# A change to a kernel

A Trainium2 kernel in Tile. Each change is traced through the code before it is run; then its result is given, and at the end why.

## The inputs

From the reference program:

~~~python
D_MODEL = 1024
BATCH = 1
SEQ = 512
DEPTH = 1
PLE_DIM = 256
MLA_HEADS = 8
MLA_NOPE_DIM = 64
MLA_ROPE_DIM = 32
MLA_V_DIM = 64
Q_LORA_RANK = 384
KV_LORA_RANK = 256
SB_HEADS = 8
SB_HEAD_DIM = 64
MLA_WIDTH = MLA_HEADS * MLA_V_DIM
SB_WIDTH = SB_HEADS * SB_HEAD_DIM
MIX_WIDTH = MLA_WIDTH + SB_WIDTH
IN_SPLITS = (Q_LORA_RANK,
             Q_LORA_RANK + KV_LORA_RANK,
             Q_LORA_RANK + KV_LORA_RANK + MLA_ROPE_DIM,
             Q_LORA_RANK + KV_LORA_RANK + MLA_ROPE_DIM + SB_WIDTH,
             Q_LORA_RANK + KV_LORA_RANK + MLA_ROPE_DIM + 2 * SB_WIDTH)
IN_COLS = Q_LORA_RANK + KV_LORA_RANK + MLA_ROPE_DIM + 3 * SB_WIDTH
ROPE_THETA = 10000.0
Q_BLOCK = 128
N_EXPERTS = 32
TOP_K = 4
D_FF = 1024
SWIGLU_LIMIT = 7.0
SWIGLU_ALPHA = 1.702
EXPERT_BLOCK = 128
RMS_EPS = 1e-6
MAX_POS_OFFSET = 4096
kernel_name = "hybrid_mla_stickbreak_moe_ple"
_drawn_inputs = setup_inputs
def setup_inputs(seed: int = 0) -> dict:
    key = jax.random.key(seed)
    ks = jax.random.split(key, 24)
    def nrm(k, shape, scale):
        return jax.random.normal(k, shape, jnp.float32) * scale
    def gain(k, shape):
        return 1.0 + 0.05 * jax.random.normal(k, shape, jnp.float32)
    offsets = jax.random.randint(ks[2], (BATCH, 1), 0, MAX_POS_OFFSET, dtype=jnp.int32)
    positions = offsets + jnp.arange(SEQ, dtype=jnp.int32)[None, :]
    return {
        'x': nrm(ks[0], (BATCH, SEQ, D_MODEL), 1.0),
        'p': nrm(ks[1], (DEPTH, BATCH, SEQ, PLE_DIM), 1.0),
        'positions': positions,
        'w_in': nrm(ks[3], (DEPTH, D_MODEL, IN_COLS), D_MODEL ** -0.5),
        'g_attn': gain(ks[4], (DEPTH, D_MODEL)),
        'g_cq': gain(ks[5], (DEPTH, Q_LORA_RANK)),
        'w_uq': nrm(ks[6], (DEPTH, Q_LORA_RANK, MLA_HEADS * (MLA_NOPE_DIM + MLA_ROPE_DIM)), Q_LORA_RANK ** -0.5),
        'g_ckv': gain(ks[7], (DEPTH, KV_LORA_RANK)),
        'w_ukv': nrm(ks[8], (DEPTH, KV_LORA_RANK, MLA_HEADS * (MLA_NOPE_DIM + MLA_V_DIM)), KV_LORA_RANK ** -0.5),
        'g_out_mla': gain(ks[9], (DEPTH, MLA_WIDTH)),
        'g_out_sb': gain(ks[10], (DEPTH, SB_WIDTH)),
        'w_o': nrm(ks[11], (DEPTH, MIX_WIDTH, D_MODEL), MIX_WIDTH ** -0.5),
        'g_moe': gain(ks[12], (DEPTH, D_MODEL)),
        'w_router': nrm(ks[13], (DEPTH, D_MODEL, N_EXPERTS), D_MODEL ** -0.5),
        'b_router': nrm(ks[14], (DEPTH, N_EXPERTS), 0.01),
        'w_gu': nrm(ks[15], (DEPTH, N_EXPERTS, D_MODEL, 2 * D_FF), D_MODEL ** -0.5),
        'b_gu': nrm(ks[16], (DEPTH, N_EXPERTS, 2 * D_FF), 0.01),
        'w_dn': nrm(ks[17], (DEPTH, N_EXPERTS, D_FF, D_MODEL), D_FF ** -0.5),
        'b_dn': nrm(ks[18], (DEPTH, N_EXPERTS, D_MODEL), 0.01),
        'g_ple': gain(ks[19], (DEPTH, D_MODEL)),
        'w_ple_gate': nrm(ks[20], (DEPTH, D_MODEL, D_MODEL), D_MODEL ** -0.5),
        'w_ple_proj': nrm(ks[21], (DEPTH, PLE_DIM, D_MODEL), PLE_DIM ** -0.5),
        'g_final': gain(ks[22], (D_MODEL,)),
    }
def setup_inputs(seed=0):
    import zlib
    import numpy as np
    out = dict(_drawn_inputs(seed))
    spreads = {}
    factors = {'b_router': 2.859, 'b_gu': 8.0, 'b_dn': 8.0, 'g_ple': 8.0}
    for name, (base, spread) in spreads.items():
        noise = np.random.default_rng([zlib.crc32(name.encode()), seed]).standard_normal(out[name].shape)
        drawn = base * np.exp(spread * noise) if base else spread * noise
        out[name] = __import__('jax').numpy.asarray(drawn.astype(out[name].dtype))
    for name, factor in factors.items():
        out[name] = (out[name] * factor).astype(out[name].dtype)
    return out
~~~

## The kernel

This version passes the check below. Parts that the changes do not touch are left out, as marked.

~~~python
import math
from contextlib import ExitStack
import concourse.bass as bass
import concourse.tile as tile
from concourse import mybir
from concourse.bass import ds
from concourse._compat import with_exitstack
F32 = mybir.dt.float32
F16 = mybir.dt.float16
BF16 = mybir.dt.bfloat16
I32 = mybir.dt.int32
U32 = mybir.dt.uint32
AF = mybir.ActivationFunctionType
OP = mybir.AluOpType
AX = mybir.AxisListType
PSUM = bass.MemoryType.PSUM
P = 128
D = 1024
SEQ = 512
NT = SEQ // P
KD = D // P
NE = 32
TOPK = 4
EPS = 1e-6
# ... lines 25 to 35 left out
def hybrid_layer(ctx: ExitStack, tc: tile.TileContext, x, p, positions, w_in, g_attn, g_cq, w_uq, g_ckv,
                 w_ukv, g_out_mla, g_out_sb, w_o, g_moe, w_router, b_router, w_gu, b_gu, w_dn, b_dn,
                 g_ple, w_ple_gate, w_ple_proj, g_final, out):
    nc = tc.nc
    V, A, G, PE, SY = nc.vector, nc.scalar, nc.gpsimd, nc.tensor, nc.sync
    def bc(ap, n):
        return ap.to_broadcast(n)
# ... lines 43 to 46 left out
    cst = ctx.enter_context(tc.tile_pool(name="cst", bufs=1))
    rawp = ctx.enter_context(tc.tile_pool(name="rawp", bufs=2))
    hlp = ctx.enter_context(tc.tile_pool(name="hlp", bufs=2))
    small = ctx.enter_context(tc.tile_pool(name="small", bufs=2))
    raw2 = ctx.enter_context(tc.tile_pool(name="raw2", bufs=2, reuse_waits="tile"))
    hl2 = ctx.enter_context(tc.tile_pool(name="hl2", bufs=1, reuse_waits="tile"))
    s8p = ctx.enter_context(tc.tile_pool(name="s8p", bufs=2, reuse_waits="tile"))
# ... lines 54 to 56 left out
    ap_ = att.enter_context(tc.tile_pool(name="att", bufs=1, reuse_waits="tile"))
    po = att.enter_context(tc.tile_pool(name="po", bufs=2, space=PSUM, reuse_waits="tile"))
    pz = att.enter_context(tc.tile_pool(name="pz", bufs=2, space=PSUM, reuse_waits="tile"))
    pm = att.enter_context(tc.tile_pool(name="pm", bufs=2, space=PSUM, reuse_waits="tile"))
    def tmp32():
        return ap_.tile([P, 512], F32, name="t32", tag="t32", bufs=6)
    def load(name, ap, kk, n, eng=None, pool=None):
        r = (pool or rawp).tile([P, 4096], F32, name="raw", tag="raw")
        v = r[:, :kk * n].rearrange("p (k n) -> p k n", k=kk)
        if ap is not None:
            (eng or SY).dma_start(v, ap)
        return v
    def split_pieces(v, n):
        t = hlp.tile([P, 2, 4096], F16, name="whl", tag="raw")
        hv, lv = (t[:, q].rearrange("p (k n) -> p k n", k=v.shape[1]) for q in range(2))
        w = v.shape[2] // n
        for m in range(n):
            q = slice(m * w, (m + 1) * w)
# ... lines 75 to 80 stand in the diff
        hv, lv = (t[:, q, :kk * n].rearrange("p (k n) -> p k n", k=kk) for q in range(2))
        if scales is None:
            for k in range(0, kk, -(-kk // 2)):
                q = slice(k, min(kk, k + -(-kk // 2)))
                A.activation(hv[:, q], v[:, q], AF.Copy, scale=SW)
                V.scalar_tensor_tensor(lv[:, q], v[:, q], SW, hv[:, q], op0=OP.mult, op1=OP.subtract)
        else:
            for k in range(kk):
                A.activation(hv[:, k], v[:, k], AF.Copy, scale=scales[:, k:k + 1])
                V.scalar_tensor_tensor(lv[:, k], v[:, k], scales[:, k:k + 1], hv[:, k], op0=OP.mult,
                                       op1=OP.subtract)
        return hv, lv
    def kview(ap):
        return ap.rearrange("(k p) f -> p k f", p=P)
    acc = cst.tile([P, NT, D], F32, name="acc")
    xv = x.rearrange("(i p) d -> p i d", p=P)
    for i in range(NT):
        SY.dma_start(acc[:, i], xv[:, i])
    wiv = kview(w_in)
    r_qs = load("qs", None, KD, 512)
    for m in range(4):
        SY.dma_start(r_qs[:, :, m * P:(m + 1) * P], wiv[:, :, 672 + m * P:672 + (m + 1) * P])
    posi = ap_.tile([NT, 2 * P], I32, name="posi", tag="t16h", bufs=T16)[:, :P]
    A.dma_start(posi, positions[0].rearrange("(i p) -> i p", p=P))
    t_ = tmp32()
    rows, jp, posr = t_[:48, :P], t_[:, P:2 * P], t_[:NT, 2 * P:3 * P]
    r0 = 0
    gcol = {}
    for name, g in (("attn", g_attn), ("cq", g_cq), ("ckv", g_ckv), ("om", g_out_mla), ("os", g_out_sb),
                    ("moe", g_moe), ("ple", g_ple)):
        n = g.shape[1] // P
        A.dma_start(rows[r0:r0 + n], g[0].rearrange("(k p) -> k p", p=P))
        gcol[name] = (r0, n)
        r0 += n
    G.iota(jp, pattern=[[1, P]], base=0, channel_multiplier=-1, allow_small_or_imprecise_dtypes=True)
    identf = cst.tile([P, P], F32, name="identf")
    V.tensor_scalar(identf, jp, 0.0, None, op0=OP.is_equal)
    ident = cst.tile([P, P], F16, name="ident")
    V.tensor_copy(ident, identf)
    identb = ap_.tile([P, P], BF16, name="identb")
    V.tensor_copy(identb, identf)
    cmask = ap_.tile([P, P], BF16, name="cmask")
    V.tensor_scalar(cmask, jp, 0.0, NEG, op0=OP.is_gt, op1=OP.mult)
    smask = ap_.tile([P, P], BF16, name="smask")
    V.tensor_scalar(smask, jp, 0.0, NEG, op0=OP.is_le, op1=OP.mult)
# ... lines 126 to 131 left out
    before = cst.tile([P, P], F16, name="before")
    V.tensor_scalar(before, jp, 0.0, None, op0=OP.is_gt)
    slots = cst.tile([P, P], F16, name="slots")
    G.iota(slots, pattern=[[1, P]], base=-SHIFT, channel_multiplier=0, allow_small_or_imprecise_dtypes=True)
    slotf = cst.tile([P, P], F32, name="slotf")
    G.iota(slotf, pattern=[[1, P]], base=0, channel_multiplier=0, allow_small_or_imprecise_dtypes=True)
    pcol = cst.tile([P, 1], F32, name="pcol")
    G.iota(pcol, pattern=[[0, 1]], base=0, channel_multiplier=1, allow_small_or_imprecise_dtypes=True)
    mhalf = cst.tile([P, 8], F32, name="mhalf")
# ... lines 141 to 146 left out
    def rstd_of(ss, n, mul=1.0, name="rs"):
# ... lines 148 to 155 left out
        A.activation(hi, src, AF.Copy, scale=scale)
        V.scalar_tensor_tensor(lo, src, scale, hi, op0=OP.mult, op1=OP.subtract)
    def mm3(ps, ah, al, bh, bl, first, last):
        PE.matmul(ps, ah, bh, start=first, stop=False, skip_group_check=True)
        PE.matmul(ps, ah, bl, start=False, stop=False, skip_group_check=True)
        PE.matmul(ps, al, bh, start=False, stop=last, skip_group_check=True)
    def mmp(name="mm"):
        return pm.tile([P, 512], F32, name=name, tag="mm")
    def ptp():
        return mmp("tp")
# ... lines 166 to 169 left out
    gw = cst.tile([P, 48], F32, name="gw")
# ... lines 171 to 185 left out
    V.tensor_scalar(nrd, nrd, -MAGIC, None, op0=OP.add)
    c1 = 6.28125
    c2 = float(np.float32(np.floor((2 * math.pi - c1) * 2 ** 21) / 2 ** 21))
    c3 = 2 * math.pi - c1 - c2
    for c in (c1, c2, c3):
        V.scalar_tensor_tensor(ang, nrd, -c, ang, op0=OP.mult, op1=OP.add)
    V.tensor_scalar(ang, ang, math.pi, -math.pi, op0=OP.min, op1=OP.max)
    sin_t = ap_.tile([P, NT, 16], F32, name="sin_t")
    A.activation(sin_t, ang, AF.Sin)
    V.scalar_tensor_tensor(ang, ang, -1.0, ang, op0=OP.mult, op1=OP.max)
    V.tensor_scalar(ang, ang, -1.0, math.pi / 2, op0=OP.mult, op1=OP.add)
    cos_t = ap_.tile([P, NT, 16], F32, name="cos_t")
    sin_i = A.activation(cos_t, ang, AF.Sin)
    junk = cst.tile([P, D], BF16, name="junk")
    epsc = cst.tile([P, 1], F32, name="epsc")
    V.memset(epsc, EPS)
    xs2 = [s8p.tile([P, 2, D], F32, name="xs", tag="s8") for _ in range(2)]
    xs = [xs2[i // 2][:, i % 2] for i in range(NT)]
    for i in range(NT):
        ss = small.tile([P, 1], F32, name="ss", bufs=4)
        A.activation(junk, acc[:, i], AF.Square, accum_out=ss)
        sq_ = A.activation(ss, ss, AF.Sqrt, scale=1.0 / D, bias=epsc)
        r = small.tile([P, 1], F32, name="rx", bufs=4)
        V.reciprocal(r, ss)
        V.tensor_scalar(xs[i], acc[:, i], r, None, op0=OP.mult)
    pl_ = A.preload_act_table_set("natural_log_exp_and_others")
# ... lines 212 to 214 left out
    t_ = raw2.tile([P, 2, KD, SEQ], F16, name="uT", tag="raw")
    uTh, uTl = t_[:, 0], t_[:, 1]
    for k in range(KD):
        ps = mmp("xtp")
        for i in range(NT):
            PE.transpose(ps[:, i * P:(i + 1) * P], xs[i][:, k * P:(k + 1) * P], identf)
        hl(uTh[:, k], uTl[:, k], ps, gc("attn")[:, k:k + 1])
    sqh = s8p.tile([P, 8, SEQ], F16, name="sqh", tag="s8")
    sql = s8p.tile([P, 8, SEQ], F16, name="sql", tag="s8")
    def sb_unit(w, off, m, scale):
        ps = mmp()
        for k in range(KD):
            mm3(ps, w[0][:, k, m * P:(m + 1) * P], w[1][:, k, m * P:(m + 1) * P], uTh[:, k], uTl[:, k],
                k == 0, k == KD - 1)
        hl(sqh[:, off + m], sql[:, off + m], ps, scale / S)
    def tok_proj(ps, ah, al, w, c0, c1):
# ... lines 231 to 236 stand in the diff
    vsh, vsl, cqh, cql = t_[:, :4], t_[:, 4:8], t_[:, 8:11], t_[:, 11:14]
    def vs_unit(i, w):
        ps = mmp()
        tok_proj(ps, tk(uTh, i), tk(uTl, i), w, 0, 512)
        hl(vsh[:, i], vsl[:, i], ps, SX / S)
    ckh = ap_.tile([P, 2, SEQ], F16, name="ckh", tag="m2", bufs=2)
    ckl = ap_.tile([P, 2, SEQ], F16, name="ckl", tag="m2", bufs=2)
    kr = ap_.tile([P, NT, 32], F32, name="kr")
    cs3 = ap_.tile([P, 3, 384], F32, name="cs", tag="cs")
# ... lines 246 to 252 stand in the diff
        A.activation(cs[:, :n], ps[:, :n], AF.Copy, scale=1.0 / S)
        A.activation(junk[:, :n], ps[:, :n], AF.Square, scale=1.0 / S, accum_out=ss)
        r = rstd_of(ss, n)
        V.tensor_scalar(cs[:, :n], cs[:, :n], r, None, op0=OP.mult)
        if nr:
            V.tensor_scalar(kr[:, i], ps[:, n:n + nr], 1.0 / S, None, op0=OP.mult)
            rope(kr[:, i:i + 1], i, 1)
        def rest():
            tp = ptp()
# ... lines 262 to 268 stand in the diff
        t = small.tile([P, 2, 8, 16], F32, name="rt", tag="rt", bufs=1)
        x1, x2 = x12[:, :, :16], x12[:, :, 16:]
        t1, t2 = t[:, 0, :h], t[:, 1, :h]
        V.tensor_tensor(t1, x2, sb, op=OP.mult)
        V.tensor_tensor(t2, x1, sb, op=OP.mult)
        V.tensor_tensor(x1, x1, cb, op=OP.mult)
        V.tensor_tensor(x2, x2, cb, op=OP.mult)
        V.tensor_tensor(x1, x1, t1, op=OP.subtract)
        V.tensor_tensor(x2, x2, t2, op=OP.add)
    wrt = ap_.tile([P, KD, NE], F32, name="wrt")
    SY.dma_start(wrt, kview(w_router[0]))
    brt = ap_.tile([P, NE], F32, name="brt")
    SY.dma_start(brt, b_router.to_broadcast([P, NE]))
    rmoe = ap_.tile([P, NT], F32, name="rmoe")
# ... lines 283 to 285 left out
    btab = rm.tile([64, 2 * D], F16, name="btab")
    uhl = []
# ... lines 288 to 291 left out
    def router_w():
        V.tensor_scalar(erow, slotf[:96, :NE].rearrange("p (o e) -> p o e", o=1).to_broadcast([96, 3, NE]), -1.0, 31.0,
                        op0=OP.mult, op1=OP.add)
        V.tensor_scalar(erow[:, :, 0:1], erow[:, :, 0:1], 200000.0, None, op0=OP.add)
        V.tensor_scalar(erow[:, :, 1:2], erow[:, :, 1:2], 100000.0, None, op0=OP.add)
        t96 = tmp32()[:96, :96]
        V.tensor_tensor(t96, erow.rearrange("p a e -> p (a e)"), identf[:96, :96], op=OP.mult)
        V.tensor_reduce(ecol, t96, axis=AX.X, op=OP.add)
        V.memset(permbd, 0.0)
        V.tensor_tensor(st256, identf[:64, 0:2], identf[:64, 32:34], op=OP.add)
        V.tensor_scalar(st256, st256, SW, None, op0=OP.mult)
        V.tensor_tensor(wrt, wrt, gc("moe").rearrange("p (k o) -> p k o", o=1).to_broadcast([P, KD, NE]), op=OP.mult)
        V.tensor_scalar(brt, brt, SX, None, op0=OP.mult)
    def bias_l():
        later["bgr"] = load("bgu", None, 1, 2 * D)[:, 0]
        for q in range(2):
            SY.dma_start(later["bgr"][q * 32:(q + 1) * 32], b_gu)
    def bias_w():
        b = later["bgr"]
        for c in range(0, 2 * D, 512):
            t = ap_.tile([P, 512], F16, name="bth", tag="t16h", bufs=T16)[32:64]
# ... lines 313 to 318 stand in the diff
    kT = {}
    def head_transposes(t, th, tl):
        for g in range(2):
            ps = ptp()
            for h in range(4):
                PE.transpose(ps[:96, h * P:(h + 1) * P], t[:, g * 4 + h], identf)
            hl(th[:, g * 4:(g + 1) * 4], tl[:, g * 4:(g + 1) * 4],
               ps[:96].rearrange("p (h t) -> p h t", h=4), SX)
    def kv_unit(i):
        if i == 0:
            t_ = raw2.tile([P, 2, 8, SEQ], F16, name="kT", tag="raw")
            kT[0], kT[1] = t_[:, 0], t_[:, 1]
        t = ap_.tile([P, 8, 96], F32, name="kt", tag="qkt", bufs=2)
# ... lines 332 to 338 stand in the diff
            vl = vml[:, i, hg * 256:(hg + 1) * 256].rearrange("p (h c) -> p h c", h=4)
            hl(vh, vl, v[:, :, 64:], SX / S)
        later["k", i] = lambda: head_transposes(t, tk(kT[0][:96], i), tk(kT[1][:96], i))
    t_ = hl2.tile([P, 2, 8, SEQ], F16, name="qT", tag="raw")
    qT = [t_[:, 0], t_[:, 1]]
    def q_unit(i):
# ... lines 345 to 351 stand in the diff
        later["q", i] = lambda: head_transposes(t, tk(qT[0][:96], i), tk(qT[1][:96], i))
    def tmp16():
        return (ap_.tile([P, 512], F16, name="t16h", tag="t16h", bufs=T16),
                ap_.tile([P, 512], F16, name="t16l", tag="t16l", bufs=T16))
    def sb_stages(i, hs, o):
        w = len(hs) * (i + 1) * P
        q_ = slice(i * P, (i + 1) * P)
        st = {}
        def blk(t, n, j):
            c = (n * (i + 1) + j) * P
            return t[:, c:c + P]
        def scores():
            z = pz.tile([P, 512], F32, name="z", tag="z")
            first = True
            for n, h in enumerate(hs):
                pp = slice((h % 2) * 64, (h % 2) * 64 + 64)
                for j in range(i + 1):
                    k_ = slice(j * P, (j + 1) * P)
                    mm3(blk(z, n, j), sqh[pp, 4 + h // 2, k_], sql[pp, 4 + h // 2, k_], sqh[pp, h // 2, q_],
                        sql[pp, h // 2, q_], first, False)
                    first = False
                PE.matmul(blk(z, n, i), identb, smask, start=False, stop=True, skip_group_check=True)
            st["z"] = z
        def soft():
            t = tmp32()[:, :w]
            zz = st["z"][:, :w]
            A.activation(t, zz, AF.Abs)
            A.activation(t, t, AF.Exp, scale=-1.0)
            A.activation(t, t, AF.Ln, bias=1.0)
            V.scalar_tensor_tensor(t, zz, 0.0, t, op0=OP.max, op1=OP.add)
            sh, sl = tmp16()
            V.tensor_copy(sh[:, :w], t)
            V.tensor_tensor(sl[:, :w], t, sh[:, :w], op=OP.subtract)
            st["s"] = sh, sl
        def sums():
            for n in range(len(hs)):
                for j in range(i + 1):
                    for jj in range(j, i + 1):
                        for s_ in st["s"]:
                            PE.matmul(blk(st["z"], n, j), ntri if jj == j else nones, blk(s_, n, jj), start=False,
                                      stop=jj == i, skip_group_check=True)
        def probs():
            t = tmp32()[:, :w]
            A.activation(t, st["z"][:, :w], AF.Exp)
            ah, al = tmp16()
# ... lines 397 to 399 left out
        def pv():
            ah, al = st["a"]
# ... lines 402 to 407 left out
    def mla_stages(i, hs, o, rsum):
        n = (i + 1) * P
        w = len(hs) * n
        st = {}
        def scores():
            qh, ql = (tk(t_, i) for t_ in qT)
            ps = pz.tile([P, 512], F32, name="s", tag="s")
            for m, h in enumerate(hs):
                r = ps[:, m * n:(m + 1) * n]
                mm3(r, qh[:96, h], ql[:96, h], kT[0][:96, h, :n], kT[1][:96, h, :n], True, False)
                PE.matmul(r[:, n - P:], identb, cmask, start=False, stop=True, skip_group_check=True)
            st["s"] = ps
        def soft():
            ps = st["s"]
            mx = small.tile([P, 4], F32, name="mx", bufs=4)
# ... lines 423 to 425 left out
            pt = tmp32()
            for m, h in enumerate(hs):
                A.activation(pt[:, m * n:(m + 1) * n], ps[:, m * n:(m + 1) * n], AF.Exp, scale=sc,
                             bias=mx[:, m:m + 1], accum_out=rsum()[:, h:h + 1])
            st["p"] = pt
        def transposes():
            for c in range(0, w, P):
                PE.transpose(st["s"][:, c:c + P], st["p"][:, c:c + P], identf)
        def parts():
            st["h"] = tmp16()
            hl(st["h"][0][:, :w], st["h"][1][:, :w], st["s"][:, :w], 1024.0)
        def pv():
            ph, pl = st["h"]
            for m, h in enumerate(hs):
                for j in range(i + 1):
                    c = m * n + j * P
                    mm3(o()[:, h], ph[:, c:c + P], pl[:, c:c + P], vmh[:, j, h * 64:(h + 1) * 64],
                        vml[:, j, h * 64:(h + 1) * 64], j == 0, j == i)
        return scores, soft, transposes, parts, pv
    def units(i):
        g = {3: 1, 2: 1, 1: 2, 0: 4}[i]
        if g > 1:
            return [list(range(a + b, a + b + 2 * g, 2)) for b in range(0, 8, 2 * g) for a in range(2)]
        return [[h] for h in range(8)]
    mT = {}
# ... lines 451 to 459 stand in the diff
            acco[i, g] = po.tile([P, 8, 64], F32, name="o%d" % g, tag="o")
        return acco[i, g]
    def rsum_of(i):
        if i not in rs_t:
            rs_t[i] = small.tile([P, 8], F32, name="rsum", bufs=3)
        return rs_t[i]
    def group_out(i, g):
        ps = acco.pop((i, g))
        o = ap_.tile([P, 512], F32, name="o", tag="qkt", bufs=2)
        if g == 0:
            rsum = rs_t.pop(i)
            rr = small.tile([P, 8], F32, name="rr")
            V.tensor_scalar(rsum, rsum, 1024.0 * SX, None, op0=OP.mult)
            V.reciprocal(rr, rsum)
            V.tensor_tensor(o.rearrange("p (h d) -> p h d", h=8), ps,
                            rr.rearrange("p (h o) -> p h o", o=1).to_broadcast([P, 8, 64]), op=OP.mult)
        else:
            A.activation(o, ps.rearrange("p h d -> p (h d)"), AF.Copy, scale=1.0 / (1024.0 * SX))
        ss = small.tile([P, 1], F32, name="sso", bufs=4)
        A.activation(junk[:, :512], o, AF.Square, accum_out=ss)
        r = rstd_of(ss, 512)
        V.tensor_scalar(o, o, r, None, op0=OP.mult)
        def rest():
            if i not in mT:
                mT[i] = (ap_.tile([P, KD, P], F16, name="mTh", tag="m2", bufs=2),
                         ap_.tile([P, KD, P], F16, name="mTl", tag="m2", bufs=2))
            tp = ptp()
            for k in range(4):
                PE.transpose(tp[:, k * P:(k + 1) * P], o[:, k * P:(k + 1) * P], identf)
            hl(mT[i][0][:, g * 4:(g + 1) * 4], mT[i][1][:, g * 4:(g + 1) * 4],
               tp.rearrange("p (k t) -> p k t", k=4), SX)
# ... lines 491 to 521 stand in the diff
        i8 = small.tile([P, 8], U32, name="i8v")
        V.max(t8, lg)
        V.max_index(i8, t8, lg)
        idf = small.tile([P, 4], F32, name="idf")
        V.tensor_copy(idf, i8[:, :4])
        eq = small.tile([P, 4, 2 * NE], F32, name="eq", tag="rt", bufs=1)[:, :, :NE]
        V.tensor_tensor(eq, slotf[:, :NE].rearrange("p (o e) -> p o e", o=1).to_broadcast([P, 4, NE]),
                        idf.rearrange("p (k o) -> p k o", o=1).to_broadcast([P, 4, NE]), op=OP.is_equal)
        with nc.allow_low_precision(reason="zeros and one 1"):
            V.tensor_reduce(M16[:, i], eq.rearrange("p k e -> p e k"), axis=AX.X, op=OP.add)
        for ii in range(NT - 1, i - 1, -1):
            PE.matmul(ps[:, NE:2 * NE], before if ii == i else onesm, M16[:, ii], start=ii == NT - 1, stop=ii == i)
        V.scalar_tensor_tensor(posf[:, i], M16[:, i], -float(SHIFT), ps[:, NE:2 * NE], op0=OP.mult, op1=OP.add)
        def gates():
            nmx = small.tile([P, 1], F32, name="nmx")
            V.tensor_scalar(nmx, t8[:, 0:1], -1.0 / SX, None, op0=OP.mult)
            ex = small.tile([P, NE], F32, name="ex")
            A.activation(ex, lg, AF.Exp, scale=1.0 / SX, bias=nmx)
            V.tensor_tensor(ex, ex, M16[:, i], op=OP.mult)
            gs = small.tile([P, 1], F32, name="gs")
            V.tensor_reduce(gs, ex, axis=AX.X, op=OP.add)
            V.reciprocal(gs, gs)
            V.tensor_scalar(gs, gs, SX, None, op0=OP.mult)
            hl(X3[:, i, 0], X3[:, i, 1], ex, gs)
        return gates
    def u_parts(i, q):
        c = slice(q * 512, (q + 1) * 512)
# ... lines 549 to 571 stand in the diff
            gu, dn = w_gu[reg], w_dn[reg]
        else:
            gu = w_gu[ds(reg, 1)].rearrange("o d f -> (o d) f")
            dn = w_dn[ds(reg, 1)].rearrange("o d f -> (o d) f")
        gv, dv = kview(gu), kview(dn)
        r = []
        for q in (0, 2, 1, 3):
            r.append(lambda pool=None, q=q: load("gu", gv[:, :, q * 512:(q + 1) * 512], KD, 512, pool=pool))
        for q in range(2):
            r.append(lambda pool=None, q=q: load("dn", dv[:, q * 4:(q + 1) * 4], 4, D, pool=pool))
# ... lines 582 to 584 left out
    loaders["t"] = [lambda pool: load("pj", kview(w_ple_proj[0]), 2, D, pool=pool),
                    lambda pool: load("g0", wpv[:, :, :512], KD, 512, pool=pool),
                    lambda pool: load("g1", wpv[:, :, 512:], KD, 512, pool=pool)]
    def load_chunk(s_, q):
        if s_ not in loaders:
            reg = s_ if s_ < 2 else SY.value_load(order[0:1, s_:s_ + 1], min_val=0, max_val=NE - 1)
# ... lines 591 to 597 left out
    def issue(upto):
        nonlocal nld
        while nld < min(upto, len(jobs)) and (jobs[nld][0] in (0, 1) or "order" in later):
            raws[jobs[nld]] = load_chunk(*jobs[nld])
            nld += 1
    NATIVE = [c < 128 for c in CAPS]
    def advance(upto):
        nonlocal nsp, nhl
        while nsp <= min(upto, len(jobs) - 1):
            issue(nsp + RUN)
            j = jobs[nsp]
            if j[1] == 5 and NATIVE[j[0]]:
                parts[j] = None
            else:
                parts[j] = split(raws[j], pool=hlp if nhl % 3 else hl2)
                nhl += 1
            nsp += 1
# ... lines 615 to 620 stand in the diff
        sb_unit(w_qs, 0, m, 0.5)
    w_ks = split(r_ks)
    r_vs = load("vs", wiv[:, :, 1696:2208], KD, 512)
    for m in range(4):
        sb_unit(w_ks, 4, m, 0.25)
    w_vs = split(r_vs)
    r_cq = load("cq", wiv[:, :, 0:384], KD, 384)
    for i in range(NT):
# ... lines 629 to 636 stand in the diff
    def uq_w():
        wq["kv"] = split(later["r_ukv"], gc("ckv", gw))
# ... lines 639 to 724 stand in the diff
    ph_ = moe.enter_context(tc.tile_pool(name="ph", bufs=4, space=PSUM, reuse_waits="tile"))
    py_ = moe.enter_context(tc.tile_pool(name="py", bufs=2, space=PSUM, reuse_waits="tile"))
    pg_ = moe.enter_context(tc.tile_pool(name="pg", bufs=2, space=PSUM, reuse_waits="tile"))
    uh, ul = uhl
    issue(RUN)
    def pg(name="pg"):
        return pg_.tile([P, 512], F32, name=name, tag="pg")
    slots2 = mk.tile([P, P], F16, name="slots2")
    G.iota(slots2.rearrange("p (a s) -> p a s", a=2), pattern=[[0, 2], [1, 64]], base=-SHIFT, channel_multiplier=0,
# ... lines 734 to 741 left out
    def sort_rank():
        M3 = mk.tile([P, NT, 3, NE], F16, name="M3")
        V.tensor_copy(M3, M16.rearrange("p i (o e) -> p i o e", o=1).to_broadcast([P, NT, 3, NE]))
        cps = pg()
        for i in range(NT):
            PE.matmul(cps[:96, 0:NE], onesm[:, :96], M16[:, i], start=i == 0, stop=i == NT - 1)
        for i in range(NT):
            PE.matmul(cps[:96, NE:NE + 1], M3[:, i].rearrange("p a e -> p (a e)"), onesm[:, :1], start=i == 0,
                      stop=i == NT - 1)
        krow = mk.tile([96, NE], F32, name="krow")
        V.scalar_tensor_tensor(krow, cps[:96, :NE], 32.0, erow[:, 0], op0=OP.mult, op1=OP.add)
        kcol = mk.tile([96, 1], F32, name="kcol")
        V.scalar_tensor_tensor(kcol, cps[:96, NE:NE + 1], 32.0, ecol, op0=OP.mult, op1=OP.add)
# ... lines 755 to 758 left out
        V.tensor_scalar(gtm, krow, kcol, None, op0=OP.is_gt)
        V.tensor_reduce(rank, gtm, axis=AX.X, op=OP.add)
# ... lines 761 to 765 left out
    def sort_cols():
        xps = pg_.tile([P, 1024], F16, name="xps", tag="pg")
        for i in range(NT):
            PE.transpose(xps[:96, i * P:(i + 1) * P], X3[:, i].rearrange("p a e -> p (a e)"), ident)
# ... lines 770 to 800 left out
        V.tensor_scalar(nb, over, 0.0, None, op0=OP.is_gt)
# ... lines 802 to 807 left out
        V.tensor_tensor_scan(cb, nb, zr, 0.0, op0=OP.add, op1=OP.add)
        V.tensor_copy(tot, cb[0:1, NE - 1:NE])
        bpos = mk.tile([P, 1], F32, name="bpos")
        V.tensor_scalar(tb, cb, pcol, None, op0=OP.is_le)
        V.tensor_reduce(bpos, tb, axis=AX.X, op=OP.add)
# ... lines 813 to 815 left out
        V.tensor_tensor(fs, cb, nb, op=OP.subtract)
# ... lines 817 to 820 left out
        V.tensor_tensor(tb, boh, fs, op=OP.mult)
# ... lines 822 to 852 left out
    def gather(oh, gate, c, dup, parts=True):
# ... lines 854 to 858 left out
        for n in range(2 if parts else 1):
            us = (uhl[n],) if parts else uhl
# ... lines 861 to 869 left out
        ps = pg()
# ... lines 871 to 876 left out
        tp = pg_.tile([P, 1024], F16, name="ohT_ps", tag="pg")
# ... lines 878 to 911 left out
    def act_split(lv, c):
        t = mp.tile([P, 4, 2, P], F16, name="acts", bufs=2)
        w = c if c <= 64 else P
        ah, al = t[:, :, 0, :c], t[:, :, 1, :c]
        if c <= 64:
            t = t.rearrange("p m a c -> p m (a c)")
            ah, al = t[:, :, :c], t[:, :, c:2 * c]
        hl(ah, al, lv, SX / S)
        return (t[:, :, :2 * c] if c <= 64 else None), ah, al
    def down(y, act, raw, w, j, c, last):
        for m in range(4):
            for n in range(2):
                first, end = j == 0 and m == 0, last and m == 3
# ... lines 925 to 928 left out
                both, ah, al = act
# ... lines 930 to 943 left out
    def combine(group):
        for i in range(NT):
            for n in range(2):
                ps = pg()
                last = len(group) - 1
# ... lines 949 to 954 left out
    def overflow():
        nover = nc.values_load(tot[0:1, 0:1], min_val=0, max_val=MAXBLK)
        with tc.For_i(0, nover, 1) as b:
# ... lines 958 to 961 left out
            st = mp.tile([P, 1], F32, name="st")
# ... lines 963 to 992 left out
    for ns_, s_ in enumerate(RUNS):
# ... lines 994 to 1004 left out
        for j in range(2):
            w = take(s_, 4 + j)
            raw = raws.pop((s_, 4 + j))
# ... lines 1008 to 1022 left out
        return pt_.tile([P, 512], F32, name=name, tag="tp")
# ... lines 1024 to 1030 left out
        ps = tps_()
# ... lines 1032 to 1043 left out
    for i in range(NT):
        ss = small.tile([P, 1], F32, name="ss", bufs=4)
# ... lines 1046 to 1051 left out
        ps = tps_()
# ... lines 1053 to 1056 left out
    for i in range(NT):
# ... lines 1058 to 1064 left out
        ss = small.tile([P, 1], F32, name="ssf", bufs=4)
# ... lines 1066 to 1073 left out
def kernel(**inputs):
# ... lines 1075 to 1081 left out
    for name in _INS:
        a = _np.ascontiguousarray(inputs[name])
        arrays[f"in_{name}_dram"] = a
        args.append(nc.dram_tensor(f"in_{name}_dram", a.shape, _mybir.dt.from_np(a.dtype), kind="ExternalInput").ap())
    for i, (shape, dtype) in enumerate(_OUTS):
        dt = _mybir.dt.from_np(_np.dtype(dtype))
        args.append(nc.dram_tensor(f"out_{i}_dram", shape, dt, kind="ExternalOutput").ap())
# ... lines 1089 to 1093 left out
~~~

## The check

Each version is built for the chip and then run in the instruction-level simulator with its race detector on. The run must end, and the outputs must be finite and agree with the reference within bounds. A version can fail by a data race, a semaphore race, a deadlock, NaN or inf, wrong values, a read of memory that it has not written, or a refusal by the build. The simulator fills memory that was never written with NaN and refuses most reads of bytes that still belong to an earlier tile. Tile gives a tile its slot at its first write; tiles of one tag take their slots in the order in which the code first writes them, while other ready work may be reordered; a deadlock over slots is found when the kernel is built.

## Change 1, to the kernel above

~~~diff
--- before.py
+++ after.py
@@ -75,6 +75,15 @@
             A.activation(hv[:, :, q], v[:, :, q], AF.Copy, scale=SW)
             V.scalar_tensor_tensor(lv[:, :, q], v[:, :, q], SW, hv[:, :, q], op0=OP.mult, op1=OP.subtract)
         return hv, lv
+    def split_steps(v, scales, key):
+        kk, n = v.shape[1], v.shape[2]
+        t = hlp.tile([P, 2, 4096], F16, name="whl", tag="raw")
+        hv, lv = (t[:, q, :kk * n].rearrange("p (k n) -> p k n", k=kk) for q in range(2))
+        wq[key] = hv, lv
+        for k in range(kk):
+            A.activation(hv[:, k], v[:, k], AF.Copy, scale=scales[:, k:k + 1])
+            V.scalar_tensor_tensor(lv[:, k], v[:, k], scales[:, k:k + 1], hv[:, k], op0=OP.mult, op1=OP.subtract)
+            yield 0.6 * n
     def split(v, scales=None, pool=None):
         kk, n = v.shape[1], v.shape[2]
         t = (pool or hlp).tile([P, 2, 4096], F16, name="whl", tag="raw")
@@ -231,6 +240,11 @@
         kk = w[0].shape[1]
         for k in range(kk):
             mm3(ps, ah[:, k], al[:, k], w[0][:, k, c0:c1], w[1][:, k, c0:c1], k == 0, k == kk - 1)
+    def tok_steps(ps, ah, al, w, c0, c1):
+        kk = w[0].shape[1]
+        for k in range(kk):
+            mm3(ps, ah[:, k], al[:, k], w[0][:, k, c0:c1], w[1][:, k, c0:c1], k == 0, k == kk - 1)
+            yield 1.26 * (c1 - c0)
     def tk(t, i):
         return t[:, :, i * P:(i + 1) * P]
     t_ = raw2.tile([P, 16, 512], F16, name="vscq", tag="raw")
@@ -246,7 +260,7 @@
     ncs = [0]
     def c_unit(i, w, n, nr, th, tl):
         ps = mmp()
-        tok_proj(ps[:, :n + nr], tk(uTh, i), tk(uTl, i), w, 0, n + nr)
+        yield from tok_steps(ps[:, :n + nr], tk(uTh, i), tk(uTl, i), w, 0, n + nr)
         ss = small.tile([P, 1], F32, name="ssc", bufs=4)
         cs = cs3[:, ncs[0] % 3]
         ncs[0] += 1
@@ -262,7 +276,7 @@
             for k in range(n // P):
                 PE.transpose(tp[:, k * P:(k + 1) * P], cs[:, k * P:(k + 1) * P], identf)
             hl(tk(th, i), tk(tl, i), tp[:, :n].rearrange("p (k t) -> p k t", t=P), SX)
-        return rest
+        later[i, n] = rest
     def rope(x12, i, h):
         cb = cos_t[:, i:i + 1].to_broadcast([P, h, 16])
         sb = sin_t[:, i:i + 1].to_broadcast([P, h, 16])
@@ -313,6 +327,7 @@
             A.activation(btab[0:32, c:c + 512], b[0:32, c:c + 512], AF.Copy, scale=SX)
             A.activation(t, b[32:64, c:c + 512], AF.Copy, scale=SX)
             V.scalar_tensor_tensor(btab[32:64, c:c + 512], b[32:64, c:c + 512], SX, t, op0=OP.mult, op1=OP.subtract)
+            yield 300
     wq = {}
     vmh = ap_.tile([P, NT, 512], F16, name="vmh")
     vml = ap_.tile([P, NT, 512], F16, name="vml")
@@ -332,7 +347,7 @@
         V.tensor_copy(t[:, :, 64:], kr[:, i:i + 1].to_broadcast([P, 8, 32]))
         for hg in range(2):
             ps = mmp()
-            tok_proj(ps, tk(ckh, i), tk(ckl, i), wq["kv"], hg * 512, (hg + 1) * 512)
+            yield from tok_steps(ps, tk(ckh, i), tk(ckl, i), wq["kv"], hg * 512, (hg + 1) * 512)
             v = ps.rearrange("p (h c) -> p h c", h=4)
             A.activation(t[:, hg * 4:(hg + 1) * 4, :64], v[:, :, :64], AF.Copy, scale=1.0 / S)
             vh = vmh[:, i, hg * 256:(hg + 1) * 256].rearrange("p (h c) -> p h c", h=4)
@@ -345,7 +360,7 @@
         t = ap_.tile([P, 8, 96], F32, name="qt", tag="qkt", bufs=2)
         for hg in range(2):
             ps = mmp()
-            tok_proj(ps[:, :384], tk(cqh, i), tk(cql, i), wq["q"], hg * 384, (hg + 1) * 384)
+            yield from tok_steps(ps[:, :384], tk(cqh, i), tk(cql, i), wq["q"], hg * 384, (hg + 1) * 384)
             A.activation(t[:, hg * 4:(hg + 1) * 4], ps[:, :384].rearrange("p (h c) -> p h c", h=4), AF.Copy,
                          scale=1.0 / S)
         rope(t[:, :, 64:], i, 8)
@@ -451,9 +466,16 @@
     dense = []
     def fill(ns):
         while dense and ns > 0:
-            c, f = dense.pop(0)
-            f()
-            ns -= c
+            d = dense[0]
+            if callable(d):
+                dense.pop(0)
+                d()
+                ns -= 300
+                continue
+            try:
+                ns -= next(d)
+            except StopIteration:
+                dense.pop(0)
     acco, rs_t = {}, {}
     def acc_o(i, g):
         if (i, g) not in acco:
@@ -491,31 +513,40 @@
         return rest
     def wo_unit(i, n):
         ps = mmp()
-        tok_proj(ps, *mT[i], wq["o", n], 0, 512)
+        yield from tok_steps(ps, *mT[i], wq["o", n], 0, 512)
         V.scalar_tensor_tensor(acc[:, i, n * 512:(n + 1) * 512], ps, 1.0 / S, acc[:, i, n * 512:(n + 1) * 512],
                                op0=OP.mult, op1=OP.add)
-    def route_a(i):
-        ss = small.tile([P, 1], F32, name="ssm", bufs=4)
-        A.activation(junk, acc[:, i], AF.Square, accum_out=ss)
-        G.tensor_scalar(rmoe[:, i:i + 1], ss, 1.0 / D, EPS, op0=OP.mult, op1=OP.add)
-        G.tensor_tensor(rmoe[:, i:i + 1], rmoe[:, i:i + 1], mhalf[:, :1], op=OP.pow)
-        hT = []
-        for q in range(2):
-            tp = ptp()
-            for k in range(4):
-                PE.transpose(tp[:, k * P:(k + 1) * P], acc[:, i, (q * 4 + k) * P:(q * 4 + k + 1) * P], identf)
-            t = tmp32()
-            if q:
-                V.tensor_copy(t, tp)
-            else:
-                A.activation(t, tp, AF.Copy)
-            hT.append(t)
-        later["h", i] = hT
-    def route_b(i):
-        hT = later.pop(("h", i))
-        ps = mmp()
-        for k in range(KD):
-            PE.matmul(ps[:, :NE], hT[k // 4][:, (k % 4) * P:(k % 4 + 1) * P], wrt[:, k], start=k == 0, stop=k == KD - 1)
+    def route_half(i, q, st, last=False):
+        c = slice(q * 512, (q + 1) * 512)
+        if not q:
+            st["ss"] = small.tile([P, 2], F32, name="ssm", bufs=4)
+            st["ps"] = pz.tile([P, 512], F32, name="lps", tag="s") if last else mmp("lps")
+        tp = pz.tile([P, 512], F32, name="htp", tag="z") if last else ptp()
+        for k in range(4):
+            PE.transpose(tp[:, k * P:(k + 1) * P], acc[:, i, (q * 4 + k) * P:(q * 4 + k + 1) * P], identf)
+        A.activation(junk[:, :512], acc[:, i, c], AF.Square, accum_out=st["ss"][:, q:q + 1])
+        t = tmp32()
+        if q:
+            V.tensor_copy(t, tp)
+        else:
+            A.activation(t, tp, AF.Copy)
+        if q:
+            r = rmoe[:, i:i + 1]
+            G.tensor_tensor(r, st["ss"][:, 0:1], st["ss"][:, 1:2], op=OP.add)
+            G.tensor_scalar(r, r, 1.0 / D, EPS, op0=OP.mult, op1=OP.add)
+            G.tensor_tensor(r, r, mhalf[:, :1], op=OP.pow)
+        yield 450
+        for k in range(4):
+            PE.matmul(st["ps"][:, :NE], t[:, k * P:(k + 1) * P], wrt[:, q * 4 + k], start=q + k == 0, stop=q + k == 4)
+        yield 450
+    def route(i):
+        st = {}
+        yield from route_half(i, 0, st)
+        yield from route_half(i, 1, st)
+        gates = route_top(i, st["ps"])
+        yield 300
+        gates()
+    def route_top(i, ps):
         lg = small.tile([P, NE], F32, name="lg")
         V.scalar_tensor_tensor(lg, ps[:, :NE], rmoe[:, i:i + 1], brt, op0=OP.mult, op1=OP.add)
         t8 = small.tile([P, 8], F32, name="t8v")
@@ -549,23 +580,27 @@
         un = tmp32()
         V.scalar_tensor_tensor(un, acc[:, i, c], rmoe[:, i:i + 1], gmb[:, c], op0=OP.mult, op1=OP.mult)
         hl(uhl[0][:, i, c], uhl[1][:, i, c], un, SX)
-    def run_units(us, ns):
-        n = len(us)
+    def run_ticks(ticks):
+        n = len(ticks)
         for k in range(n + 2):
-            now = us[k] if k < n else []
-            prev = us[k - 1] if 0 < k <= n else []
-            old = us[k - 2] if k >= 2 else []
-            for u in prev:
+            now, ns, pre = ticks[k] if k < n else ([], FLUSH, None)
+            prev = ticks[k - 1][0] if 0 < k <= n else []
+            old = ticks[k - 2][0] if k >= 2 else []
+            if pre is not None:
+                pre()
+            for u, _ in prev:
                 u[2]()
-            for u in now:
+            for u, _ in now:
                 u[0]()
-            for u in prev:
+            for u, _ in prev:
                 u[3]()
-            for u in now:
+            for u, _ in now:
                 u[1]()
             fill(ns)
-            for u in old:
+            for u, end in old:
                 u[4]()
+                if end is not None:
+                    end()
     later = {}
     def chunk_loads(reg):
         if isinstance(reg, int):
@@ -615,6 +650,7 @@
     def take(s_, q):
         advance(jobs.index((s_, q)) + AHEAD)
         return parts.pop((s_, q))
+    FLUSH = 2600
     w_qs = split_pieces(r_qs, 4)
     r_ks = load("ks", wiv[:, :, 1184:1696], KD, 512)
     for m in range(4):
@@ -629,8 +665,6 @@
         vs_unit(i, w_vs)
     w_cq = split(r_cq)
     r_ckv = load("ckv", wiv[:, :, 384:672], KD, 288)
-    def c_first(i, w, n, nr, th, tl):
-        later[i, n] = c_unit(i, w, n, nr, th, tl)
     def ckv_w():
         later["w"] = split(r_ckv)
         later["r_uq"] = load("uq", kview(w_uq), 3, 768)
@@ -639,86 +673,106 @@
         wq["q"] = split(later["r_uq"], gc("cq", gw))
     def ukv_l():
         later["r_ukv"] = load("ukv", kview(w_ukv), 2, 1024)
+    def ckv_unit(i):
+        yield from c_unit(i, later["w"], 256, 32, ckh, ckl)
+    def call(*key):
+        dense.append(lambda: later.pop(key)())
     for i in range(NT):
-        dense.append((3900, lambda i=i: c_first(i, w_cq, 384, 0, cqh, cql)))
+        dense.append(c_unit(i, w_cq, 384, 0, cqh, cql))
         if i == 1:
-            dense.append((0, ckv_w))
+            dense.append(ckv_w)
         if i:
-            dense.append((200, lambda i=i: later[i - 1, 384]()))
-    dense.append((0, ukv_l))
+            call(i - 1, 384)
+    dense.append(ukv_l)
     for i in range(NT):
-        dense.append((2900, lambda i=i: c_first(i, later["w"], 256, 32, ckh, ckl)))
-        dense.append((200, (lambda i=i: later[i - 1, 256]()) if i else (lambda: later[3, 384]())))
+        dense.append(ckv_unit(i))
+        call(*((i - 1, 256) if i else (3, 384)))
         if i == 0:
-            dense.append((0, uq_w))
-    dense.append((200, lambda: later[3, 256]()))
+            dense.append(uq_w)
+    call(3, 256)
     for i in range(NT):
-        dense.append((2600, lambda i=i: kv_unit(i)))
-        dense.append((400, lambda i=i: later["k", i]()))
-    dense.append((2900, lambda: q_unit(3)))
-    dense.append((400, lambda: later["q", 3]()))
+        dense.append(kv_unit(i))
+        call("k", i)
+    dense.append(q_unit(3))
+    call("q", 3)
     def sb_units(i):
         return [sb_stages(i, hs, lambda: acc_o(i, 1)) for hs in units(i)]
     def mla_units(i):
         return [mla_stages(i, hs, lambda: acc_o(i, 0), lambda: rsum_of(i)) for hs in units(i)]
-    def zipped(a, b):
+    rest1 = {}
+    def zipped(a, b, ns, end, pre=None):
         n = max(len(a), len(b))
         r = []
         for k in range(n):
-            r.append(a[k * len(a) // n:(k + 1) * len(a) // n] + b[k * len(b) // n:(k + 1) * len(b) // n])
+            us = a[k * len(a) // n:(k + 1) * len(a) // n] + b[k * len(b) // n:(k + 1) * len(b) // n]
+            us = [(u, None) for u in us]
+            if k == n - 1:
+                us[-1] = (us[-1][0], end)
+            r.append((us, ns, None if k else pre))
         return r
-    def wo_split(n):
-        wq["o", n] = split(later["r_wo", n], gw[:, gcol["om"][0]:gcol["om"][0] + 8])
-    run_units([[u] for u in sb_units(3)], 6200)
-    fill(1e9)
     def wo_load(n):
         later["r_wo", n] = load("wo%d" % n, kview(w_o)[:, :, n * 512:(n + 1) * 512], KD, 512)
-    gmb = ap_.tile([P, 1152], F32, name="gmb", tag="cs")
-    SY.dma_start(gmb[:, :D], g_moe[0:1].to_broadcast([P, D]))
-    bias_l()
-    wo_load(0)
-    dense.append((0, bias_w))
-    dense.append((0, lambda: wo_load(1)))
-    for i in (2, 1, 0):
-        dense.append((2900, lambda i=i: q_unit(i)))
-        dense.append((400, lambda i=i: later["q", i]()))
-    dense.append((0, router_w))
-    rest = [group_out(3, 1)]
-    run_units(zipped(mla_units(3), sb_units(2)), 1300)
-    fill(1e9)
-    def route(i):
-        later["g", i] = route_b(i)
-    for i in (3, 2, 1, 0):
-        rest.append(group_out(i, 0))
+    def wo_split(n):
+        yield from split_steps(later["r_wo", n], gw[:, gcol["om"][0]:gcol["om"][0] + 8], ("o", n))
+    def first_end():
+        rest1[3] = group_out(3, 1)
+    def first_pre():
+        nonlocal gmb
+        fill(1e9)
+        gmb = ap_.tile([P, 1152], F32, name="gmb", tag="cs")
+        SY.dma_start(gmb[:, :D], g_moe[0:1].to_broadcast([P, D]))
+        bias_l()
+        wo_load(0)
+        dense.append(bias_w())
+        dense.append(lambda: wo_load(1))
+        dense.append(q_unit(2))
+        call("q", 2)
+        dense.append(wo_split(0))
+        for i in (1, 0):
+            dense.append(q_unit(i))
+            call("q", i)
+        dense.append(router_w)
+    def tile_end(i):
+        rest0 = group_out(i, 0)
+        fill(1e9)
+        rest1.pop(i)()
+        if i:
+            rest1[i - 1] = group_out(i - 1, 1)
         if i == 3:
-            dense.append((0, lambda: wo_split(0)))
-            dense.append((0, lambda: wo_split(1)))
-            dense.append((0, lambda: issue(2)))
+            dense.append(wo_split(1))
+            dense.append(lambda: issue(2))
         if i == 1:
-            dense.append((0, lambda: issue(3)))
-            uhl += [s8p.tile([P, NT, D], F16, name=n_, tag="s8") for n_ in ("uh", "ul")]
-            for ii in (3, 2):
-                for q in range(2):
-                    dense.append((300, lambda ii=ii, q=q: u_parts(ii, q)))
-        if i == 0:
-            dense.append((0, lambda: advance(0)))
-        for f in rest:
-            dense.append((250, f))
+            dense.append(lambda: issue(3))
+            uhl.extend(s8p.tile([P, NT, D], F16, name=n_, tag="s8") for n_ in ("uh", "ul"))
+        if not i:
+            return rest0
+        dense.append(rest0)
         for n in range(2):
-            dense.append((5200, lambda i=i, n=n: wo_unit(i, n)))
-            if i == 0:
-                dense.append((0, lambda n=n: u_parts(1, n)))
-        dense.append((1700, lambda i=i: route_a(i)))
-        dense.append((1000, lambda i=i: route(i)))
-        if i:
-            dense.append((0, lambda i=i: later["g", i]()))
-            rest = [group_out(i - 1, 1)]
-            us = zipped(mla_units(i - 1), sb_units(i - 2) if i > 1 else [])
-            run_units(us, 11000 / (len(us) + 2))
-    fill(1e9)
+            dense.append(wo_unit(i, n))
+            if i == 1:
+                dense.extend(lambda q=q: u_parts(3 - n, q) for q in range(2))
+        dense.append(route(i))
+    def last_end():
+        later["rest0"] = tile_end(0)
+    gmb = None
+    run_ticks(zipped(sb_units(3), [], 6200, first_end)
+              + zipped(mla_units(3), sb_units(2), 1300, lambda: tile_end(3), first_pre)
+              + zipped(mla_units(2), sb_units(1), 1600, lambda: tile_end(2))
+              + zipped(mla_units(1), sb_units(0), 2600, lambda: tile_end(1))
+              + zipped(mla_units(0), [], 2600, last_end))
+    later.pop("rest0")()
+    advance(0)
+    for q in range(2):
+        u_parts(1, q)
+    st = {}
+    for n in range(2):
+        dense.append(wo_unit(0, n))
+        dense.append(route_half(0, n, st, True))
+        fill(1e9)
+    top = route_top(0, st["ps"])
     for q in range(2):
         u_parts(0, q)
-    later["g", 0]()
+    top()
     att.close()
     moe = ExitStack()
     mp = mk = moe.enter_context(tc.tile_pool(name="moe", bufs=1, reuse_waits="tile"))
~~~

### Trace

1. Hunks in order.
 - `split_steps`: a generator; one `hlp` tile (tag "raw", [P,2,4096] F16), filling `wq[key]`.
 - `tok_steps`: generator form of `tok_proj`.
 - `c_unit`, `kv_unit`, `q_unit`, `bias_w`, `wo_unit`: now yield; `c_unit` stores `later[i, n]` itself.
 - `fill`: runs callables (cost 300) or steps generators.
 - `route_half`/`route`/`route_top` replace `route_a`/`route_b`; `ssm` becomes [P,2]; the last tile uses `pz` tags "z" and "s".
 - `run_ticks` pipelines across tiles with `pre` and `end` hooks.
 - Driver: `first_pre`, `first_end`, `tile_end`, `last_end`, and a tail for token tile 0.

2. `fill`. `d = dense[0]`: a plain function is popped and run; a generator is stepped by `next(d)` and popped at `StopIteration`. Generators are not callable, so `callable(d)` tells the two apart. Code after a last yield runs at the next step, before any later entry, so `call("k", i)` finds its `later` key. The line `dense.pop(0)` under `except StopIteration` closes that.

3. PSUM. `po` 2 + `pz` tags z and s at 2 each + `pm` 2 = 8 banks, unchanged. In `route_half`, `start=q + k == 0` is true only at q=0,k=0, and `stop=q + k == 4` only at q=1,k=3, so the eight matmuls form one group. `route_top` then opens a second group at columns NE:2*NE with `start=ii == NT - 1`; the Trainium skill's PSUM page says that this clears written bits over the bank but keeps the data, and the first group has already ended. No sum is lost.

4. Do "mm" slots jam in `route`? tp0 is written first, copied to `t`, and then `lps` is first written by the matmul after the yield. tp1 takes the slot that tp0 frees through `A.activation(t, tp, AF.Copy)`. Two slots suffice because `fill` finishes one generator before the next, and `tile_end` calls `fill(1e9)` before `rest1.pop(i)()`.

5. Do "qkt" slots (bufs=2) jam? `first_end` runs at k=9 and holds one for `rest1[3]`; `tile_end(3)` runs at k=17 and takes a second in `group_out(3, 0)`. A q_unit still pending then would need a third, before `rest1.pop(3)()`. The budget at k=8..17 is 8×1300 + 2×1600 = 13600, and each fill spends at least its budget. Costs: bias_w 4×300 = 1200; wo_load 300; q_unit(2) 6×484 = 2903; call 300; wo_split(0) 8×307 = 2458; q1 and q0 with calls 3203 each. That is 13567, below 13600. So q0's transposes are out by k=17, and `router_w` as well. After that, `rest1[2]` takes the slot that `rest1.pop(3)()` releases. No jam.

6. `hlp` slots: wq["q"] holds one; wq["kv"] is last read by kv_unit(3), before `first_pre`'s `fill(1e9)` returns, so `wo_split(0)` has a slot. `wo_split(1)` is queued in `tile_end(3)`, after q0. `wq["o", n]` is the key `("o", n)` passed in, so the name matches. `raw` slots: bgr and wo0, then wo1 after `bias_w`; two suffice.

7. Order of accumulators. `end` hangs on `us[-1]` of the last tick. With 8 mla and 4 sb units the last tick holds both; with 4 and 2 also. Thus `group_out(i, 0)` and `group_out(i - 1, 1)` come after all their `u[4]`. The next tick's `acc_o` tiles come later, so the two `po` slots rotate cleanly. `mT` is made in `rest1.pop(i)()` before `rest0` is queued.

8. Who fills `uhl`? It is made in `tile_end(1)` as two [P, NT, D] F16 tiles with tag "s8", in slots earlier used by `xs`, then `sqh`/`sql`. Each `u_parts(i, q)` writes only `uhl[0][:, i, c], uhl[1][:, i, c]`. Eight distinct (i, q) calls are needed. The tail makes `u_parts(1, q)` and `u_parts(0, q)`. Tiles 3 and 2 must come from `dense.extend(lambda q=q: u_parts(3 - n, q) for q in range(2))` within `for n in range(2)`.

9. Is `n` bound at creation? The argument is a generator expression whose element is a lambda with default `q=q`. `q` is thereby fixed to 0 or 1. `n` is not a default; it is a free variable of `tile_end`, read when the lambda is called. By hand for i=1: n=0 appends wo_unit(1,0) and two lambdas; n=1 appends wo_unit(1,1) and two more; then `dense.append(route(i))` and the function returns. No `fill` runs inside that loop; the only one in `tile_end` is above it. All four lambdas therefore run later, in `fill` at k=30 or after, with n=1: u_parts(2,0), u_parts(2,1), u_parts(2,0), u_parts(2,1). The `wo_unit(i, n)` calls pass n as an argument and are unaffected.

10. Does another line write tile 3? The removed text had `for ii in (3, 2)` with `lambda ii=ii, q=q`; it is gone. No remaining printed call names 3. So `uhl[0][:, 3]` and `uhl[1][:, 3]`, 2 KiB per partition each, keep the bytes of an earlier tile of tag "s8".

11. Who reads them? `uh, ul = uhl` goes to the mixture part, and `gather` takes `us = (uhl[n],) if parts else uhl`. Its matmul lines are left out, but the position and gate tables cover all NT token tiles, including tile 3, and expert inputs for those 128 tokens have no other printed source. A gather over all token tiles reads the unwritten quarter; even a one-hot zero does not shield it from the check.

12. The rest, briefly. `gmb` is assigned through `nonlocal` before any `u_parts`. In the tail, `route_half(0, n, st, True)` follows `wo_unit(0, n)`, so each half of `acc[:, 0]` is updated before it is transposed. `advance(0)` comes after tile 0's attention, so qT's `hl2` slot can free. GpSimd works only on SBUF operands `st["ss"]`, `rmoe` and `mhalf`. None of these fails sooner.

13. Forecast: the slot and bank arithmetic holds, but the late-bound `n` is certain on every schedule. Token tile 3 of `uhl` is never written, and the mixture part's read of it should be refused as bytes of an earlier tile, or else yield NaN. The refusal is met first, before an output can be compared.

Verdict before the run: it reads memory that it has not written, or goes out of bounds (chance of passing: 3 in 100).

### Result

The version read memory that it had not written, or went out of bounds.

~~~text
RuntimeError: Attempt to read data for sbuf tensor uh_3556 (id: 398) accessed memory that's potentially conflicting with
  - sqh_270 (line 231, id: 43)
~~~

## Trying a fix

Steps 8 to 10 found this fault. The message's `uh_3556` is `uhl[0]`, whose token tile 3 no `u_parts` call writes because `n` is read late; its bytes still belong to `sqh_270`, an earlier tile of tag "s8". The repair has to bind `n` when each lambda is made.

~~~diff
--- before.py
+++ after.py
@@ -751,5 +751,5 @@
             dense.append(wo_unit(i, n))
             if i == 1:
-                dense.extend(lambda q=q: u_parts(3 - n, q) for q in range(2))
+                dense.extend(lambda n=n, q=q: u_parts(3 - n, q) for q in range(2))
         dense.append(route(i))
     def last_end():
~~~

With `n=n` as a default, the queued calls are tiles 3 and 2 with both halves, and the tail adds tiles 1 and 0, so all eight parts of `uh` and `ul` are written. No tile or slot is added. `n` is a local of `tile_end` and is visible where the default is evaluated. What remains is a second fault in the slot order or the tail that the early stop hid; the build had already passed, which speaks against a slot deadlock. Chance of passing: 88 in 100.

The patched version passed the check.

The run confirms the cause and the cure: with `n` bound, `u_parts` is queued for tiles 3 and 2, both tiles are written, and no later fault showed in the simulator. The patched version was not run on a chip. The patch adds no order and gives up no part of the change. No other printed queued lambda reads a loop variable late.

## Why change 1 failed

The rule is Python's closure binding, read from the code: a free variable of a lambda is looked up at the call, a default value when the lambda is made. Before the change, `lambda ii=ii, q=q: u_parts(ii, q)` bound both indices as defaults. A chip would be harmed too: no code puts tile 3's values there, so any gather of those 128 tokens would take stale attention data, with no error to show it (not run).

The trace in hindsight. The right cause was reached. Step 9 decided it, with step 8's count of eight needed calls and step 10's search for another writer. Recounted: `tile_end(1)` runs at k=29, so the lambdas run at k=30 or after; the budget of step 5 is 8×1300 + 2×1600 = 13600 against 13567; the stale quarter is 1024×2 bytes = 2 KiB per partition. Step 11 rested on left-out lines of `gather` for the reader, and step 13 left NaN open beside a refusal; the message settles that it was a refused read. The trace named no second fault, and the patched version's pass agrees with its finding that slots and banks close.

To carry over. When calls are queued for later as lambdas or generators, or such a queue is rewritten, check for every loop variable in each body whether it is bound at creation or read at the call, then list the index pairs that actually run against those that the buffer needs.
